# A change to a kernel

A Trainium2 kernel in Tile. Each change is traced through the code before it is run; then its result is given, and at the end why.

## The inputs

From the reference program:

~~~python
D_MODEL = 1024
BATCH = 1
SEQ = 256
DEPTH = 2
GRID_W = 64
CTX_LEN = 256
N_GROUPS = 4
GROUP_W = D_MODEL // 4
MIX_W = 4 * GROUP_W
SUB_W = GROUP_W // N_GROUPS
CHUNK = 128
POOL_WINDOWS = (2, 4, 8, 16)
MLA_HEADS = 4
QK_NOPE = 64
QK_ROPE = 32
V_HEAD = 64
QK_HEAD = QK_NOPE + QK_ROPE
Q_LORA = 3 * D_MODEL // 16
KV_LORA = D_MODEL // 8
ROPE_BASE = 10000.0
Q_BLOCK = 128
D_FF = 7 * D_MODEL // 2
N_EXPERTS = 8
TOP_K = 2
N_ADA = 6
EPS = 1e-6
N_DENSE = (DEPTH + 1) // 2
N_MOE = DEPTH // 2
OFF_A = 0
OFF_B = OFF_A + 2 * GROUP_W
OFF_CQ = OFF_B + GROUP_W
OFF_CKV = OFF_CQ + Q_LORA
OFF_CKR = OFF_CKV + KV_LORA
OFF_D = OFF_CKR + QK_ROPE
IN_W = OFF_D + GROUP_W
kernel_name = 'hybrid_parallel_groups_dit_block'
_drawn_inputs = setup_inputs
def setup_inputs(seed: int = 0) -> dict:
    key = jax.random.key(seed)
    ks = iter(jax.random.split(key, 40))
    def nrm(shape, scale):
        return jax.random.normal(next(ks), shape, jnp.float32) * scale
    def gain(shape, noise=0.02):
        return 1.0 + nrm(shape, noise)
    D = D_MODEL
    return {
        'x': nrm((BATCH, SEQ, D), 1.0),
        'c': nrm((BATCH, D), 1.0),
        'ctx': nrm((BATCH, CTX_LEN, D), 1.0),
        'c_ctx': nrm((D,), 1.0),
        'ada_w': nrm((DEPTH, D, N_ADA * D), 0.5 * D ** -0.5),
        'ada_b': nrm((DEPTH, N_ADA * D), 0.02),
        'norm1_g': gain((DEPTH, D)),
        'w_in': nrm((DEPTH, D, IN_W), D ** -0.5),
        'gmlp_norm_g': gain((DEPTH, GROUP_W)),
        'spatial_w': nrm((DEPTH, N_GROUPS, CHUNK, CHUNK), CHUNK ** -0.5),
        'spatial_b': gain((DEPTH, N_GROUPS, CHUNK)),
        'pool_w': nrm((DEPTH, N_GROUPS, SUB_W, SUB_W), SUB_W ** -0.5),
        'pool_scale': gain((DEPTH, GROUP_W), 0.1),
        'q_norm_g': gain((DEPTH, Q_LORA)),
        'w_uq': nrm((DEPTH, Q_LORA, MLA_HEADS * QK_HEAD), Q_LORA ** -0.5),
        'kv_norm_g': gain((DEPTH, KV_LORA)),
        'w_ukv': nrm((DEPTH, KV_LORA, MLA_HEADS * (QK_NOPE + V_HEAD)), KV_LORA ** -0.5),
        'qk_q_g': gain((DEPTH, QK_HEAD)),
        'qk_k_g': gain((DEPTH, QK_HEAD)),
        'fourier_w': nrm((DEPTH, GROUP_W, GROUP_W), GROUP_W ** -0.5),
        'w_out': nrm((DEPTH, MIX_W, D), MIX_W ** -0.5),
        'norm2_g': gain((DEPTH, D)),
        'ffn_w_gate': nrm((N_DENSE, D, D_FF), D ** -0.5),
        'ffn_w_up': nrm((N_DENSE, D, D_FF), D ** -0.5),
        'ffn_w_down': nrm((N_DENSE, D_FF, D), D_FF ** -0.5),
        'router_w': nrm((N_MOE, D, N_EXPERTS), D ** -0.5),
        'moe_w_gate': nrm((N_MOE, N_EXPERTS, D, D_FF), D ** -0.5),
        'moe_w_up': nrm((N_MOE, N_EXPERTS, D, D_FF), D ** -0.5),
        'moe_w_down': nrm((N_MOE, N_EXPERTS, D_FF, D), D_FF ** -0.5),
    }
def setup_inputs(seed=0):
    import zlib
    import numpy as np
    out = dict(_drawn_inputs(seed))
    spreads = {}
    factors = {'ctx': 5.045,
     'norm1_g': 4.306,
     'gmlp_norm_g': 8.0,
     'spatial_b': 8.0,
     'pool_scale': 2.672,
     'q_norm_g': 8.0,
     'kv_norm_g': 8.0,
     'qk_q_g': 8.0,
     'qk_k_g': 8.0,
     'norm2_g': 3.465}
    for name, (base, spread) in spreads.items():
        noise = np.random.default_rng([zlib.crc32(name.encode()), seed]).standard_normal(out[name].shape)
        drawn = base * np.exp(spread * noise) if base else spread * noise
        out[name] = jnp.asarray(drawn.astype(out[name].dtype))
    for name, factor in factors.items():
        out[name] = (out[name] * factor).astype(out[name].dtype)
    return out
~~~

## The kernel

This version passes the check below. Parts that the changes do not touch are left out, as marked.

~~~python
from contextlib import ExitStack
import numpy as np
import concourse.bass as bass
import concourse.bacc as bacc
import concourse.tile as tile
from concourse import mybir
from concourse.bass_utils import run_bass_kernel_spmd
F32 = mybir.dt.float32
F32R = mybir.dt.float32r
I32 = mybir.dt.int32
AF = mybir.ActivationFunctionType
ALU = mybir.AluOpType
AX = mybir.AxisListType
PSUM = bass.MemoryType.PSUM
D = 1024
T = 256
KT = 8
FF = 3584
NCH = 14
NE = 8
EPS = 1e-6
SCALE = 96 ** -0.5
_o = 0
CST = {}
# ... lines 25 to 28 left out
NCST = _o
_o = 0
PRS = {}
# ... lines 32 to 34 left out
NPRS = _o
_o = 0
PRB = {}
# ... lines 38 to 41 left out
NPRB = _o
def _consts():
    c = np.zeros((128, NCST), np.float32)
    def put(n, a):
        c[:, CST[n][0]:CST[n][1]] = a
# ... lines 47 to 61 left out
    col = np.tile(np.arange(64, dtype=np.float32), 4)
# ... lines 63 to 80 left out
def _pt(v):
    return v.reshape(-1, 128).T
def _layout(i):
# ... lines 84 to 88 left out
    for l in range(2):
        s = np.zeros((128, NPRS), np.float32)
        b = np.zeros((128, NPRB), np.float32)
        def ps(n, v):
            s[:, PRS[n][0]:PRS[n][0] + v.shape[1]] = v
        def pb(n, v):
            b[:v.shape[0], PRB[n][0]:PRB[n][0] + v.shape[1]] = v
# ... lines 96 to 119 left out
        if l == 1:
            pb("rw", i["router_w"][0].reshape(8, 128, 8).transpose(1, 0, 2).reshape(128, 64))
        a[f"prs{l}"], a[f"prb{l}"] = s, b
        w = i["w_in"][l]
        z = np.zeros((1024, 32), np.float32)
        cols = [w[:, 960:1088], w[:, 896:960], w[:, 1088:1120], z, w[:, 0:256], w[:, 512:768], w[:, 256:512],
                w[:, 1120:1376]]
        cat = np.concatenate(cols, axis=1)
        wi = np.empty((5, 128, 2048), np.float32)
        cat = cat.reshape(8, 128, 5, 256)
        for u in range(5):
            c5 = cat[:, :, u]
            if u < 3:
                wi[u] = c5.reshape(8, 128, 2, 128).transpose(1, 2, 0, 3).reshape(128, 2048)
            else:
                wi[u] = c5.transpose(1, 0, 2).reshape(128, 2048)
        a[f"win{l}"] = wi
        a[f"wcq{l}"] = w[:, 768:896].reshape(8, 128, 128).transpose(1, 0, 2).reshape(128, 1024)
        w = i["w_out"][l]
        if l == 0:
            w = w.reshape(8, 128, 4, 2, 128).transpose(2, 1, 3, 0, 4)
        else:
            w = w.reshape(4, 2, 128, 1024)[[3, 0, 1, 2]].transpose(0, 2, 1, 3)
        a[f"wout{l}"] = w.reshape(4, 128, 2048)
    a["ada0"] = np.concatenate(
        [i["ada_w"][0][:, :2048].reshape(8, 128, 8, 256).transpose(2, 1, 0, 3).reshape(8, 128, 2048),
         i["ada_w"][0][:, 2048:].T.reshape(16, 2, 128, 1024).transpose(0, 2, 1, 3).reshape(16, 128, 2048)])
    a["ada1"] = i["ada_w"][1].T.reshape(24, 2, 128, 1024).transpose(0, 2, 1, 3).reshape(24, 128, 2048)
    def units(g, u, d, fm):
        n = g.shape[0]
        o = np.empty((n, NCH, 3, 128, 2048), np.float32)
        if fm:
            for q, w in enumerate((g, u)):
                w = w.reshape(n, 8, 128, NCH, 2, 128).transpose(0, 3, 2, 4, 1, 5)
                o[:, :, q] = w.reshape(n, NCH, 128, 2048)
        else:
            w = np.stack([g, u]).reshape(2, n, 2, 4, 128, NCH, 256).transpose(1, 5, 2, 4, 3, 0, 6)
            o[:, :, :2] = w.reshape(n, NCH, 2, 128, 2048)
        o[:, :, 2] = d.reshape(n, NCH, 2, 128, 1024).transpose(0, 1, 3, 2, 4).reshape(n, NCH, 128, 2048)
        return o.reshape(n * NCH * 3, 128, 2048)
    a["ffn"] = units(i["ffn_w_gate"], i["ffn_w_up"], i["ffn_w_down"], True)
    a["moe"] = units(i["moe_w_gate"][0], i["moe_w_up"][0], i["moe_w_down"][0], False)
    return {k: np.ascontiguousarray(v, dtype=np.float32) for k, v in a.items()}
def build(tc, I, out):
    nc = tc.nc
    V, S, G, PE = nc.vector, nc.scalar, nc.gpsimd, nc.tensor
    def pool(name, side=None, **kw):
        if kw.get("space") != bass.MemoryType.DRAM:
            kw["reuse_waits"] = "tile"
        st = ExitStack()
        return st.enter_context(tc.tile_pool(name=name, side=side, **kw)), st.close
    per, per_close = pool("per", bufs=1, side="left")
    sm, sm_close = pool("sm", bufs=4, side="left")
    wps = []
    turns = {"raw": 0, "split": 0, "unit": 0}
    def weights(name, nraw, nw):
        wps.append((*pool(name, bufs=2, side="left"), nraw, nw))
    def ring(kind):
        i = 2 if kind == "raw" else 3
        n = turns[kind] % sum(w[i] for w in wps)
        turns[kind] += 1
        for w in wps:
            if n < w[i]:
                return w[0], w[i]
            n -= w[i]
    more = []
    newest = []
    def raw_unit(src, n=2048):
        turns["unit"] += 1
        i = turns["unit"] % (len(more) + sum(w[2] for w in wps))
        if i < len(more):
            r = more[i]()
            if isinstance(r, list):
                for k, h in enumerate(r):
                    nc.sync.dma_start(h, src[:, k * 1024:k * 1024 + 1024])
                return r
        else:
            wp, bufs = ring("raw")
            r = wp.tile([128, n], F32, tag="raw", bufs=bufs, name="raw")
        newest[:] = [nc.sync.dma_start(r, src).ins]
        return r
    def split(r):
        wp, bufs = ring("split")
        hi = wp.tile([128, 1024], F32R, tag="wh", bufs=bufs, name="wh")
        S.activation(hi, r, AF.Copy)
        lo = wp.tile([128, 1024], F32R, tag="wl", bufs=bufs, name="wl")
        V.tensor_tensor(out=lo, in0=r, in1=hi.bitcast(F32), op=ALU.subtract)
        return hi, lo
    def halves(src, n=2048):
        r = raw_unit(src, n)
        return [split(h) for h in (r if isinstance(r, list) else [r[:, a:a + 1024] for a in range(0, n, 1024)])]
    def mm3(o, wh, wl, rh, rl, start, stop, **kw):
        PE.matmul(o, wh, rh, start=start, stop=False, **kw)
        PE.matmul(o, wh, rl, start=False, stop=False, **kw)
        PE.matmul(o, wl, rh, start=False, stop=stop, **kw)
    def hilo(hi, lo, src):
        S.activation(hi, src, AF.Copy)
        V.tensor_tensor(out=lo, in0=src, in1=hi.bitcast(F32), op=ALU.subtract)
    cst = per.tile([128, NCST], F32, name="cst")
    def C(n, a=0, b=None):
        lo, hi = CST[n]
        return cst[:, lo + a:hi if b is None else lo + b]
    cT = per.tile([128, 8, 2], F32, name="cT")
    xs = [per.tile([128, 8, 256], F32, name=f"x{s}") for s in range(2)]
    prs = [per.tile([128, NPRS], F32, name=f"prs{l}") for l in range(2)]
# ... lines 225 to 229 left out
    def load_prb(l):
        prb[l] = per.tile([128, NPRB], F32, tag="prb", name=f"prb{l}")
        nc.sync.dma_start(prb[l], I[f"prb{l}"])
    def ps_(l, n, a=0, w=1):
        return prs[l][:, PRS[n][0] + a:PRS[n][0] + a + w]
    def pb_(l, n):
        return prb[l][:, PRB[n][0]:PRB[n][1]]
    ident = C("ident")
    ones = C("ones")
    ada = [per.tile([128, 48, 2], F32, name=f"ada{l}") for l in range(2)]
    c32 = per.tile([128, 8, 32], F32, name="c32")
    V.memset(c32, 0.0)
    S.activation(c32[:, :, 0:2], cT, AF.Silu)
    def adav(l, j, kt, s):
        return ada[l][:, j * 8 + kt, s:s + 1]
    a8, a8_close = pool("a8", bufs=7, side="right")
    tp, tp_close, tq_close = {}, None, None
    NB = {}
    def temps(name, **bufs):
        nonlocal tp_close, tq_close
        if tp_close is not None:
            tp_close()
            tq_close()
        tq, tq_close = pool(name + "q", bufs=1, side="right")
        tm, tp_close = pool(name, bufs=1, side="right")
        NB.update(bufs)
        tp.update({k: tq if k in ("t1", "t2") else tm for k in bufs})
    def t8(name, dt=F32R, shape=(128, 8, 256)):
        return a8.tile(list(shape), dt, tag="a8", name=name)
    def tt(tag, name, shape, dt=F32):
        return tp[tag].tile(list(shape), dt, tag=tag, bufs=NB[tag], name=name)
    def t4(name, shape=(128, 4, 256)):
        return tt("t4", name, shape)
    def t3(name):
        return tt("t3", name, (128, 2, 4, 96))
    def t2(name, shape=(128, 2, 256), dt=F32):
        return tt("t2", name, shape, dt)
    def t1(name, shape=(128, 256)):
        return tt("t1", name, shape)
    def ta(name, shape=(128, 256)):
        return tt("ta", name, shape)
    def tb(name, shape=(128, 512)):
        return TB(name, shape)
    adaw = {}
    def ada0_load(u, tiles=None):
        if tiles is None:
            tiles = [raw_unit(I["ada0"][u])]
        else:
            n = 2048 // len(tiles)
            for i, t in enumerate(tiles):
                nc.sync.dma_start(t, I["ada0"][u][:, i * n:i * n + n])
        n = 2048 // len(tiles)
        return [t[:, a:a + 256] for t in tiles for a in range(0, n, 256)]
    def ada0_unit(u):
        r = adaw[u]
        ps = PS()
        for kt in range(8):
            j = kt % 4
            PE.matmul(ps[32 * j:32 * j + 32, :256], c32[:, kt, :], r[kt],
                      start=kt < 4, stop=kt >= 4, tile_position=(0, 32 * j))
        sb = ta("adasb")
        S.activation(sb, ps[:, :256], AF.Copy)
        for m in range(2):
            PE.matmul(ps[:, 256 + 2 * m:258 + 2 * m], sb[:, m * 128:m * 128 + 128], C("sel", 0, 2), start=True, stop=True)
        V.tensor_tensor(out=ada[0][:, 2 * u:2 * u + 2, :], in0=ps[:, 256:260].rearrange("p (m i) -> p m i", m=2),
                        in1=ps_(0, "adab", 2 * u, 2)[:, :, None].to_broadcast([128, 2, 2]), op=ALU.add)
    JUNK = ["jk"]
    def ada_cols(l, u, src, n):
        r = src.rearrange("p (m k) -> p m k", m=2)
        e = V if l == 0 else V
        for m in range(2):
            for i in range(n):
                j = r[:, m] if i == n - 1 else tt(JUNK[0], "junk", (128, 1024))
                e.scalar_tensor_tensor(j, r[:, m], 1.0, cb[0][:, i], op0=ALU.mult, op1=ALU.mult,
                                       accum_out=ada[l][:, 2 * u + m, i:i + 1])
        a = ada[l][:, 2 * u:2 * u + 2, :n]
        e.tensor_tensor(out=a, in0=a, in1=ps_(l, "adab", 2 * u, 2)[:, :, None].to_broadcast([128, 2, n]), op=ALU.add)
    def rstd(ss, n, dim):
        ms = sm.tile([128, 8], F32, tag="ms", name="ms")
        V.tensor_scalar(ms[:, :n], ss, 1.0 / dim, EPS, op0=ALU.mult, op1=ALU.add)
        r = sm.tile([128, 8], F32, tag="rs", bufs=8, name="rs")
        G.tensor_tensor(out=r[:, :n], in0=ms[:, :n], in1=C("neghalf", 0, n), op=ALU.pow)
        return r
    def stats(*ss):
        n = len(ss)
        ps = PS()
        for kt in range(8):
            j = kt % 4
            for i, s in enumerate(ss):
                sq = t1("sq")
                S.activation(sq, xs[s][:, kt], AF.Square)
                PE.matmul(ps[32 * j:32 * j + 32, i * 256:i * 256 + 256], ones.to_broadcast([128, 32]), sq, start=kt < 4 and i == 0,
                          stop=kt >= 4 and i == n - 1, tile_position=(0, 32 * j), skip_group_check=True)
        sb = t2("ssb", (128, 512))
        S.activation(sb[:, :n * 256], ps[:, :n * 256], AF.Copy)
        pt = PS()
        for t in range(2 * n):
            PE.matmul(pt[:, t:t + 1], sb[:, t * 128:t * 128 + 128], C("sel", 0, 1), start=True, stop=True)
        r = rstd(pt[:, :2 * n], 2 * n, D)
        R = []
        for i in range(n):
# ... lines 331 to 334 left out
            S.activation(R[i], pr[:, :256], AF.Copy)
        return R if n > 1 else R[0]
    def modulate(l, n, jsh, jsc, s, R, kts, hi, lo=None):
        a, w = kts[0], len(kts)
        g = sm.tile([128, 8], F32, tag="gs", bufs=4, name="gs")
        V.scalar_tensor_tensor(g[:, :w], ada[l][:, jsc * 8 + a:jsc * 8 + a + w, s], 1.0, ps_(l, n, a, w), op0=ALU.add,
                               op1=ALU.mult)
        for i, kt in enumerate(kts):
            t_ = t1("nm")
            V.scalar_tensor_tensor(t_, xs[s][:, kt], g[:, i:i + 1], R, op0=ALU.mult, op1=ALU.mult)
            sh = adav(l, jsh, kt, s)
            S.activation(hi[:, kt], t_, AF.Identity, bias=sh)
            if lo is not None:
                V.scalar_tensor_tensor(lo[:, kt], t_, sh, hi[:, kt].bitcast(F32), op0=ALU.add, op1=ALU.subtract)
    ALL = list(range(8))
    def fm(w, xhl, n=256, kts=range(8), ps=None):
        ps = PW() if ps is None else ps
        last = len(xhl) - 1
        for kt in kts:
            a = slice(kt * 128, kt * 128 + 128)
            for i, (xh, xl) in enumerate(xhl):
                mm3(ps[:, i * n:i * n + n], w[0][:, a], w[1][:, a], xh[:, kt], xl[:, kt], kt == 0 and i == 0,
                    kt == 7 and i == last, skip_group_check=True)
        return ps
    def tm(ws, xhl):
        pss = [PW() for _ in xhl]
        for hf in range(2):
            for (xh, xl), ps in zip(xhl, pss):
                for k in range(4):
                    kt = 4 * hf + k
                    a = slice(k * 256, k * 256 + 256)
                    for t in range(2):
                        q = slice(t * 128, t * 128 + 128)
                        mm3(ps[:, t * 256:t * 256 + 256], xh[:, kt, q], xl[:, kt, q], ws[hf][0][:, a], ws[hf][1][:, a],
                            kt == 0 and t == 0, kt == 7 and t == 1, skip_group_check=True)
        return pss
    class St:
        pass
    def kv_in(l, st, ps_ckv, ps_g1, c0):
        st.ckvg = ta("ckvg")
        S.activation(st.ckvg, ps_ckv[:, c0:c0 + 256], AF.Copy, scale=ps_(l, "kvg"))
        sq = ta("ckvs")
        S.activation(sq, ps_ckv[:, c0:c0 + 256], AF.Square)
        st.g1 = ta("g1")
        V.tensor_copy(st.g1[64:96], ps_g1[64:96, c0:c0 + 256])
        ss = PS()
# ... lines 381 to 389 left out
    def q_in1(l, st, ps_g1, c0):
        st.cq1s = ta("cq1s", (64, 256))
        S.activation(st.cq1s, ps_g1[:64, c0:c0 + 256], AF.Square)
        st.cq1g = ta("cq1g", (64, 256))
        V.tensor_scalar(st.cq1g, ps_g1[:64, c0:c0 + 256], ps_(l, "qg", 1)[:64], None, op0=ALU.mult)
    def q_in0(l, st, ps_cq, c0):
        sq = ta("cq0s")
        S.activation(sq, ps_cq[:, c0:c0 + 256], AF.Square)
        st.cq0g = ta("cq0g")
        S.activation(st.cq0g, ps_cq[:, c0:c0 + 256], AF.Copy, scale=ps_(l, "qg", 0))
        ss = PS()
        for t in range(2):
            PE.matmul(ss[:, t:t + 1], sq[:, t * 128:t * 128 + 128], ones, start=True, stop=False)
            PE.matmul(ss[:, t:t + 1], st.cq1s[:, t * 128:t * 128 + 128], ones[:64], start=False, stop=True)
        st.qr = rstd(ss[:, :2], 2, 192)
    def headnorm(z, g, rope):
# ... lines 406 to 408 left out
        ss = sm.tile([128, 8], F32, tag="hss", name="hss")
        V.tensor_reduce(out=ss, in_=sq, axis=AX.X, op=ALU.add)
        r = rstd(ss, 8, 96)
        V.tensor_tensor(out=zf, in0=zf, in1=r[:, :, None].to_broadcast([128, 8, 96]), op=ALU.mult)
        V.tensor_tensor(out=zf, in0=zf, in1=g[:, None, :].to_broadcast([128, 8, 96]), op=ALU.mult)
        if rope:
            for t in range(2):
# ... lines 416 to 419 left out
                s4 = si.rearrange("p (a b f) -> p a b f", a=2, b=2)
                w = ta("rp", (128, 4, 32))
                w4 = w.rearrange("p h (a b f) -> p h a b f", a=2, b=2)
                for b in range(2):
# ... lines 424 to 427 left out
    def head_t(z, name, scale=1.0):
        dst = t4(name, (96, 4, 256))
        for h2 in range(2):
            ps = PS()
            pv = ps.rearrange("p (h t) -> p h t", h=2)
            for h in range(2):
                for t in range(2):
                    PE.transpose(pv[:96, h, t * 128:t * 128 + 128], z[:, t, 2 * h2 + h, :], ident)
            S.activation(dst[:, 2 * h2:2 * h2 + 2, :], pv[:96], AF.Copy, scale=scale)
        return dst
    def kv_up(l, st, rope):
        r, k = st.kr, st.k
        st.v = tt("v", "v", (128, 2, 256))
        for t in range(2):
            ps = PS()
            PE.matmul(ps, st.ckvg[:, t * 128:t * 128 + 128], pb_(l, "wukv"), start=True, stop=True)
            S.activation(k[:, t, :, :64], ps[:, :256].rearrange("p (h d) -> p h d", h=4), AF.Copy,
                         scale=r[:, t:t + 1])
            V.tensor_scalar(st.v[:, t, :], ps[:, 256:], r[:, t:t + 1], None, op0=ALU.mult)
        headnorm(k, pb_(l, "gk"), rope)
        st.kT = head_t(k, "kT")
    def q_up(l, st, rope):
        r = st.qr
        q = t3("q")
        for t in range(2):
            ps = PS()
            PE.matmul(ps[:, :384], st.cq0g[:, t * 128:t * 128 + 128], pb_(l, "wuq0"), start=True, stop=False)
            PE.matmul(ps[:, :384], st.cq1g[:, t * 128:t * 128 + 128], pb_(l, "wuq1")[:64], start=False, stop=True)
            S.activation(q[:, t].rearrange("p h d -> p (h d)"), ps[:, :384], AF.Copy, scale=r[:, t:t + 1])
        headnorm(q, pb_(l, "gq"), rope)
        st.qT = head_t(q, "qT", SCALE)
    def attend(st, keys):
        nk = 2 * len(keys)
        pts = {}
        def soft(h, t):
            sc = PSC()
            for i, ks in enumerate(keys):
                PE.matmul(sc[:, i * 256:i * 256 + 256], st.qT[:, h, t * 128:t * 128 + 128], ks.kT[:, h, :],
                          start=True, stop=True)
            m = sm.tile([128, 6], F32, tag="mx", bufs=4, name="mx")
            V.tensor_reduce(out=m[:, 0:1], in_=sc[:, :nk * 128], axis=AX.X, op=ALU.max, negate=True)
            p = tb("p")
            S.activation(p[:, :nk * 128], sc[:, :nk * 128], AF.Exp, bias=m[:, 0:1], accum_out=m[:, 1:2])
            V.reciprocal(m[:, 2:3], m[:, 1:2])
            V.tensor_scalar(p[:, :nk * 128], p[:, :nk * 128], m[:, 2:3], None, op0=ALU.mult)
            tr = PTR()
            for k in range(nk):
                PE.transpose(tr[:, k * 128:k * 128 + 128], p[:, k * 128:k * 128 + 128], ident)
            pts[h] = tb("pt", (128, 4, 128))
            S.activation(pts[h][:, :nk], tr.rearrange("p (k q) -> p k q", k=4)[:, :nk], AF.Copy)
        def soft2(pr, t):
            sc = PSC()
            for j in range(2):
                PE.matmul(sc[:, j * 256:j * 256 + 256], st.qT[:, 2 * pr + j, t * 128:t * 128 + 128],
                          keys[0].kT[:, 2 * pr + j, :], start=True, stop=True)
            m = sm.tile([128, 6], F32, tag="mx", bufs=4, name="mx")
            V.tensor_reduce(out=m[:, 0:2], in_=sc.rearrange("p (j k) -> p j k", j=2), axis=AX.X, op=ALU.max,
                            negate=True)
            p = tb("p")
            for j in range(2):
                a = slice(j * 256, j * 256 + 256)
                S.activation(p[:, a], sc[:, a], AF.Exp, bias=m[:, j:j + 1], accum_out=m[:, 2 + j:3 + j])
            V.reciprocal(m[:, 4:6], m[:, 2:4])
            p2 = p.rearrange("p (j k) -> p j k", j=2)
            V.tensor_tensor(out=p2, in0=p2, in1=m[:, 4:6, None].to_broadcast([128, 2, 256]), op=ALU.mult)
            tr = PTR()
            for k in range(4):
                PE.transpose(tr[:, k * 128:k * 128 + 128], p[:, k * 128:k * 128 + 128], ident)
            pt = tb("pt", (128, 4, 128))
            S.activation(pt.rearrange("p k q -> p (k q)"), tr, AF.Copy)
            for j in range(2):
                pts[2 * pr + j] = pt[:, 2 * j:2 * j + 2]
        def mix(pr, t):
            o = PTR()
            for k in range(nk):
                v = keys[k // 2].v
                for j in range(2):
                    h = 2 * pr + j
                    PE.matmul(o[64 * j:64 * j + 64, :128], v[:, k % 2, h * 64:h * 64 + 64], pts[h][:, k, :],
                              start=k == 0, stop=k == nk - 1, tile_position=(0, 64 * j))
            q = slice(t * 128, t * 128 + 128)
            hilo(st.mh[:, 4 + pr, q], st.ml[:, 4 + pr, q], o[:, :128])
        steps = []
        for pr in range(2):
            for t in range(2):
                if nk == 2:
                    steps.append(lambda pr=pr, t=t: (soft2(pr, t), mix(pr, t)))
                    continue
                steps.append(lambda pr=pr, t=t: soft(2 * pr, t))
                steps.append(lambda pr=pr, t=t: (soft(2 * pr + 1, t), mix(pr, t)))
        return steps
    def pri(n, fs):
        def w(f):
            def run():
                with tc.high_priority(n):
                    f()
            return run
        return [w(f) for f in fs]
    def merge(a, b):
        i = j = 0
        while i < len(a) or j < len(b):
            if j >= len(b) or (i < len(a) and i * len(b) <= j * len(a)):
                a[i]()
                i += 1
            else:
                b[j]()
                j += 1
    def gate_mix(l, st):
        ss = sm.tile([128, 2], F32, tag="vss", name="vss")
        for t in range(2):
            S.activation(t1("vsq"), st.va[:, t], AF.Square, accum_out=ss[:, t:t + 1])
        r = rstd(ss, 2, 256)
        for t in range(2):
            V.tensor_scalar(st.va[:, t], st.va[:, t], r[:, t:t + 1], None, op0=ALU.mult)
        ws = pb_(l, "ws").rearrange("p (g t) -> p g t", g=4)
        bs = pb_(l, "bs").rearrange("p (b t) -> p b t", b=2)
        for b in range(2):
            ps = PS()
            for t in range(2):
                for j in range(2):
                    g = 2 * b + j
                    PE.matmul(ps[64 * j:64 * j + 64, t * 128:t * 128 + 128], st.va[:, t, g * 64:g * 64 + 64],
                              ws[:, g, :], start=True, stop=True, tile_position=(0, 64 * j))
            y = t1("ya", (128, 2, 128))
            V.scalar_tensor_tensor(y, ps[:, :256].rearrange("p (t c) -> p t c", t=2), ps_(l, "gmlp", b),
                                   bs[:, b, None, :].to_broadcast([128, 2, 128]), op0=ALU.mult, op1=ALU.add)
            yf = y.rearrange("p t c -> p (t c)")
            V.tensor_tensor(out=yf, in0=yf, in1=st.u[:, b], op=ALU.mult)
            hilo(st.mh[:, b], st.ml[:, b], yf)
    def pool_mix(l, st):
        z = st.z
        inv = C("invc").rearrange("p (b t) -> p b t", b=2)
        s2 = t2("s2", (128, 2, 272))
        s4 = t2("s4", (128, 2, 272))
        s8 = s2[:, 1]
        V.tensor_tensor(out=s2[:, :, 1:272], in0=z[:, :, 0:271], in1=z[:, :, 1:272], op=ALU.add)
        V.tensor_tensor(out=s4[:, :, 2:271], in0=s2[:, :, 1:270], in1=s2[:, :, 3:272], op=ALU.add)
        d = t2("df")
        V.tensor_tensor(out=d[:64, 0], in0=s2[:64, 0, 8:264], in1=inv[:64, 0], op=ALU.mult)
        V.tensor_tensor(out=d[64:, 0], in0=s4[64:, 0, 8:264], in1=inv[64:, 0], op=ALU.mult)
        V.tensor_tensor(out=s8[:, 4:269], in0=s4[:, 1, 2:267], in1=s4[:, 1, 6:271], op=ALU.add)
        V.tensor_tensor(out=d[64:, 1], in0=s8[64:, 4:260], in1=s8[64:, 12:268], op=ALU.add)
        V.tensor_tensor(out=d[64:, 1], in0=d[64:, 1], in1=inv[64:, 1], op=ALU.mult)
        V.tensor_tensor(out=d[:64, 1], in0=s8[:64, 8:264], in1=inv[:64, 1], op=ALU.mult)
        V.tensor_tensor(out=d, in0=d, in1=z[:, :, 8:264], op=ALU.subtract)
        wpl = pb_(l, "wp").rearrange("p (b d) -> p b d", b=2)
        for b in range(2):
            ps = PS()
            PE.matmul(ps[:, :256], wpl[:, b, :], d[:, b], start=True, stop=True)
            sc = ps_(l, "pscale", b)
            S.activation(st.mh[:, 2 + b], ps[:, :256], AF.Copy, scale=sc)
            V.scalar_tensor_tensor(st.ml[:, 2 + b], ps[:, :256], sc, st.mh[:, 2 + b].bitcast(F32), op0=ALU.mult,
                                   op1=ALU.subtract)
    def fourier_in(st, pz):
        zd = st.zd = t2("zd")
        z0 = t1("z0")
        S.activation(z0, pz[:, :256], AF.Copy)
        V.tensor_tensor(out=zd[:, 0], in0=z0, in1=pz[:, 256:], op=ALU.add)
        V.tensor_tensor(out=zd[:, 1], in0=z0, in1=pz[:, 256:], op=ALU.subtract)
    def fourier_mix(l, st):
        cs = C("cs256").rearrange("p (t f) -> p t f", t=2)
        y = t2("fy")
        for b in range(2):
            ps = PS()
            for t in range(2):
                PE.matmul(ps[:, t * 256:t * 256 + 256], st.zd[:, t, b * 128:b * 128 + 128], cs[:, t, :], start=True, stop=True)
            a = t2("fa", (128, 2, 128, 2))
            S.activation(a, ps.rearrange("p (r c j) -> p c j r", r=2, c=2), AF.Copy)
            p2 = PS()
            PE.matmul(p2[:, :256], C("c64"), a[:, 0].rearrange("p j r -> p (j r)"), start=True, stop=False)
            PE.matmul(p2[:, :256], C("s64"), a[:, 1].rearrange("p j r -> p (j r)"), start=False, stop=True)
            V.tensor_copy(y[:, b], p2[:, :256])
        wf = pb_(l, "wf").rearrange("p (k d) -> p k d", k=2)
        for b in range(2):
            ps = PS()
            for k in range(2):
                PE.matmul(ps[:, :256], wf[:, k, b * 128:b * 128 + 128], y[:, k], start=k == 0, stop=k == 1)
            hilo(st.mh[:, 6 + b], st.ml[:, 6 + b], ps[:, :256])
    def wout(l, s, st):
        def step(u):
            for m, w in enumerate(halves(I[f"wout{l}"][u])):
                d = 2 * u + m
                ps = PW()
                for kt in KORD:
                    a = slice(kt * 128, kt * 128 + 128)
                    mm3(ps[:, :256], w[0][:, a], w[1][:, a], st.mh[:, kt], st.ml[:, kt], kt == KORD[0], kt == KORD[-1])
                x = xs[s][:, d]
                V.scalar_tensor_tensor(x, ps[:, :256], adav(l, 2, d, s), x, op0=ALU.mult, op1=ALU.add)
        return [lambda u=u: step(u) for u in range(4)]
    KORD = [6, 7, 0, 1, 2, 3, 4, 5]
    def u_out(st, b, ps, c0):
        if b == 0:
            st.u = t2("u")
        S.activation(st.u[:, b], ps[:, c0:c0 + 256], AF.Gelu_apprx_tanh)
    def v_out(st, ps):
        st.va = t2("va")
        S.activation(st.va.rearrange("p t f -> p (t f)"), ps, AF.Gelu_apprx_tanh)
    def z_out(st, b, ps, c0):
        if b == 0:
            st.z = t2("z", (128, 2, 272))
            V.memset(st.z[:, :, 0:8], 0.0)
            V.memset(st.z[:, :, 264:272], 0.0)
        V.tensor_copy(st.z[:, b, 8:264], ps[:, c0:c0 + 256])
    def new_mix(st):
        st.mh, st.ml = t8("mh"), t8("ml")
    NPRE = 3
    temps("tp0", jk=1, t4=3, t3=3, t2=8, t1=3, ta=6, tb=3, v=2, R=2)
    TB = lambda name, shape: tt("tb", name, shape)
    weights("w0", 3, 3)
    pb, pb_close = pool("pb", bufs=2, space=PSUM)
    pq, pq_close = pool("pq0", bufs=1, space=PSUM)
    PB = lambda: pb.tile([128, 512], F32, tag="b", name="b")
    turn = [0]
    def PS():
        turn[0] += 1
        return PB() if turn[0] % 5 > 2 else pq.tile([128, 512], F32, tag="b0", bufs=3, name="b0")
    PSC = PTR = lambda: PS()
    PW = lambda: pq.tile([128, 512], F32, tag="w", bufs=3, name="w")
    x_, c_ = St(), St()
    for s in (0, 1):
        nc.sync.dma_start(xs[s], I["xT"][s])
    big = lambda: [t8("adaw", F32, (128, 2048))]
    adaw[0] = ada0_load(0, big())
    adaw[4] = ada0_load(4, big())
    rw0 = t8("rw0", F32, (128, 2048))
    nc.sync.dma_start(rw0, I["win0"][0])
    adaw[1] = ada0_load(1, [t4("adaw", (128, 1024)) for _ in range(2)])
    for u in (5, 2, 6):
        adaw[u] = ada0_load(u)
    adaw[3] = ada0_load(3, [t2("adaw", (128, 512)) for _ in range(4)])
    adaw[7] = ada0_load(7, [tt(k, "adaw", (128, 512)) for k in ("v", "v", "tb", "tb")])
    R = stats(0, 1)
    ada0_unit(0)
    ada0_unit(4)
    xhl = [(t8("xh0"), t8("xl0")), (t8("xh1"), t8("xl1"))]
    for a in range(4):
        if a:
            with tc.high_priority():
                ada0_unit(a)
                ada0_unit(4 + a)
        for s in (1, 0):
            modulate(0, "n1g", 0, 1, s, R[s], [2 * a, 2 * a + 1], *xhl[s])
        if a == 0:
            ws = [split(rw0[:, 0:1024]), split(rw0[:, 1024:2048])]
            pckv, pg1 = PW(), PW()
        fm(ws[0], xhl, kts=[2 * a, 2 * a + 1], ps=pckv)
        fm(ws[1], xhl, kts=[2 * a, 2 * a + 1], ps=pg1)
    nc.sync.dma_start(cst[:, early:], I["cst"][:, early:])
    load_prb(0)
    def w0_u():
        for b, w in enumerate(halves(I["win0"][1])):
            ps = fm(w, xhl)
            u_out(x_, b, ps, 0)
            u_out(c_, b, ps, 256)
    def w0_v():
        pv = tm(halves(I["win0"][3]), xhl)
        v_out(x_, pv[0])
        v_out(c_, pv[1])
    def w0_z():
        pz = [fm(w, xhl) for w in halves(I["win0"][2])]
        for st, c0 in ((x_, 0), (c_, 256)):
            for b in range(2):
                z_out(st, b, pz[b], c0)
    def w0_d():
        pd = tm(halves(I["win0"][4]), xhl)
        fourier_in(x_, pd[0])
        fourier_in(c_, pd[1])
    kv_in(0, c_, pckv, pg1, 256)
    kv_in(0, x_, pckv, pg1, 0)
    kv_up(0, c_, False)
    for st, c0 in ((x_, 0), (c_, 256)):
        q_in1(0, st, pg1, c0)
    pcq = fm(halves(I["wcq0"], 1024)[0], xhl)
    kv_up(0, x_, True)
    q_in0(0, x_, pcq, 0)
    q_in0(0, c_, pcq, 256)
    q_up(0, x_, True)
    cb = []
    def cast_c():
        cb[:] = [t8("cb", F32, (128, 2, 1024))]
        for i in range(2):
            for k4 in range(2):
                ps = PS()
                for k in range(4):
                    PE.transpose(ps[:, k * 128:k * 128 + 128],
                                 c32[:, k4 * 4 + k, i:i + 1].to_broadcast([128, 128]), ident)
                S.activation(cb[0][:, i, k4 * 512:k4 * 512 + 512], ps, AF.Copy)
    cast_c()
    new_mix(x_)
    ada0s = lambda *us: lambda: [ada_cols(0, u, raw_unit(I["ada0"][u]), 2) for u in us]
    merge(pri(1000, attend(x_, [x_, c_])),
          [ada0s(8, 9), w0_v, w0_u, ada0s(10, 11), lambda: gate_mix(0, x_), w0_z, w0_d, lambda: fourier_mix(0, x_),
           ada0s(12, 13), ada0s(16, 17, 18, 19), lambda: q_up(0, c_, False), ada0s(14, 15), lambda: pool_mix(0, x_)])
    new_mix(c_)
    w_ = wout(0, 0, x_)
    merge([lambda: fourier_mix(0, c_), w_[0], lambda: gate_mix(0, c_)] + w_[1:] + [lambda: pool_mix(0, c_)],
          attend(c_, [c_]))
    fhl = (t8("fh"), t8("fl"))
    modulate(0, "n2g", 3, 4, 0, stats(0), ALL, *fhl)
    for f in wout(0, 1, c_):
        f()
    PS = PB
    pq_close()
    JUNK[0] = "t4"
    temps("tp1", t4=3, t3=2, t2=6, t1=3, ta=5, v=2, R=1)
    rx, rx_close = pool("rx", bufs=1, side="left")
    def ada_raw(src):
        r = rx.tile([128, 2048], F32, tag="rx", bufs=1, name="rx")
        nc.sync.dma_start(r, src)
        return r
    nc.sync.dma_start(prs[1], I["prs1"])
    pq, pq_close = pool("pq1", bufs=1, space=PSUM)
    PW = lambda: pq.tile([128, 512], F32, tag="gu", bufs=2, name="gu")
    fp, fp_close = pool("fp", bufs=2, side="right")
    def ada1_unit(u):
        ada_cols(1, u, (raw_unit if u > 14 else ada_raw)(I["ada1"][u]), 2 if u < 8 else 1)
    def ffn(s, fhl, extra):
        fh, fl = fhl
        acc = [pq.tile([128, 512], F32, tag=f"acc{i}", name=f"acc{i}") for i in range(4)]
        def down(c, hh, hl):
            for m, wd in enumerate(halves(I["ffn"][3 * c + 2])):
                for d in range(8):
                    a = slice(d * 128, d * 128 + 128)
                    o = acc[d // 2][:, (d % 2) * 256:(d % 2) * 256 + 256]
                    last = c == NCH - 1 and m == 1
                    first = c == 0 and m == 0 and d % 2 == 0
                    mm3(o, wd[0][:, a], wd[1][:, a], hh[m], hl[m], first, last and d % 2 == 1,
                        skip_group_check=True)
        prev = None
        for c in range(NCH):
            for f in extra.get(c, []):
                f()
            rg = raw_unit(I["ffn"][3 * c])
            ru = raw_unit(I["ffn"][3 * c + 1])
            hh, hl = [], []
            for m in range(2):
                ps = pq.tile([128, 512], F32, tag="gu", bufs=2, name="gu")
# ... lines 765 to 769 left out
                g = fp.tile([128, 256], F32, tag="sg", name="sg")
                S.activation(g, ps[:, :256], AF.Silu)
                V.tensor_tensor(out=g, in0=g, in1=ps[:, 256:], op=ALU.mult)
                hh.append(fp.tile([128, 256], F32R, tag="hh", bufs=3, name="hh"))
                hl.append(fp.tile([128, 256], F32R, tag="hl", bufs=3, name="hl"))
# ... lines 775 to 784 left out
    def norm2_c():
        fc.extend((t8("fh"), t8("fl")))
        modulate(0, "n2g", 3, 4, 1, stats(1), ALL, *fc)
# ... lines 788 to 790 left out
    for u in range(4):
        ex0[3 + u].append(lambda u=u: ada_cols(0, 20 + u, ada_raw(I["ada0"][20 + u]), 2))
    for u in range(8):
        ex0[3 + u].append(lambda u=u: ada1_unit(u))
    ffn(0, fhl, ex0)
    load_prb(1)
    x1, c1 = St(), St()
    xhl = []
    def l1_norm():
        xhl.append((t8("xh"), t8("xl")))
        modulate(1, "n1g", 0, 1, 0, stats(0), ALL, *xhl[0])
    def l1_kv():
        new_mix(x1)
        ws = halves(I["win1"][0])
        pckv, pg1 = fm(ws[0], xhl), fm(ws[1], xhl)
        kv_in(1, x1, pckv, pg1, 0)
        q_in1(1, x1, pg1, 0)
        kv_up(1, x1, True)
    def l1_q():
        pcq = fm(halves(I["wcq1"], 1024)[0], xhl)
        q_in0(1, x1, pcq, 0)
        q_up(1, x1, True)
    def l1_f():
        fourier_in(x1, tm(halves(I["win1"][4]), xhl)[0])
        fourier_mix(1, x1)
    def l1_u():
        for b, w in enumerate(halves(I["win1"][1])):
            u_out(x1, b, fm(w, xhl), 0)
    def l1_v():
        v_out(x1, tm(halves(I["win1"][3]), xhl)[0])
        gate_mix(1, x1)
    def l1_z():
        for b, w in enumerate(halves(I["win1"][2])):
            z_out(x1, b, fm(w, xhl), 0)
        pool_mix(1, x1)
# ... lines 826 to 828 left out
    for u in range(8, 24):
        ex1[u - 10 if u > 11 else u - 8].append(lambda u=u: ada1_unit(u))
    ffn(1, tuple(fc), ex1)
    fp_close()
# ... lines 833 to 836 left out
    TB = lambda name, shape: te.tile(list(shape), F32, tag="tb", name=name)
    pq, pq_close = pool("pq2", bufs=1, space=PSUM)
    turn = [0]
    PSC = lambda: pq.tile([128, 512], F32, tag="s", bufs=2, name="s")
    PTR = lambda: pq.tile([128, 512], F32, tag="t", bufs=2, name="t")
    def PS():
        turn[0] += 1
        return PSC() if turn[0] % 2 else PTR()
    chain = PS
    fturn = [0]
    def fill():
        fturn[0] += 1
        i = fturn[0] % 4
        return pq.tile([128, 512], F32, tag=f"acc{i}", name=f"acc{i}")
    PW = fill
    def filler(f):
        def run():
            nonlocal PS
            PS = fill
            f()
            PS = chain
        return run
    chl = [tuple(t8(n, F32R, (128, 8, 258)) for n in ("xh", "xl"))]
    ch, cl = chl[0]
    gc = sm.tile([128, 8], F32, tag="gc", bufs=1, name="gc")
# ... lines 862 to 871 left out
    PW = chain
    pg1, pckv = fm(ws[1], chl, 258), fm(ws[0], chl, 258)
    PW = fill
    cc = [t1("cc") for _ in range(2)]
    for b, (ps, a, z) in enumerate(((pckv, 0, 128), (pg1, 64, 96))):
        V.tensor_tensor(out=cc[b][a:z], in0=ps[a:z, :256], in1=Rc[a:z], op=ALU.mult)
# ... lines 878 to 884 left out
    def wout1(u, m, kt):
        if not wacc:
            wacc.extend(pq.tile([128, 512], F32, tag=f"acc{i}", name=f"acc{i}") for i in range(4))
        if m == 0:
            wraw[u] = raw_unit(I["wout1"][u])
        w = split(wraw[u][:, m * 1024:m * 1024 + 1024])
        for d in range(8):
            a = slice(d * 128, d * 128 + 128)
            mm3(wacc[d // 2][:, (d % 2) * 256:(d % 2) * 256 + 256], w[0][:, a], w[1][:, a], x1.mh[:, kt],
                x1.ml[:, kt], kt == 6 and d % 2 == 0, kt == 5 and d % 2 == 1, skip_group_check=True)
    def masks(gm, slots, numbers="iota"):
        for t in range(2):
            for i, sl in enumerate(slots):
                j = V.tensor_scalar(gm[:, t, i], C(numbers), sl[t], None, op0=ALU.is_equal)
        return j.ins
    g2 = sm.tile([128, 8], F32, tag="g2", bufs=1, name="g2")
    V.scalar_tensor_tensor(g2, ada[1][:, 32:40, 0], 1.0, ps_(1, "n2g", 0, 8), op0=ALU.add, op1=ALU.mult)
    rw = pb_(1, "rw").rearrange("p (k e) -> p k e", k=8)
    V.tensor_tensor(out=c32[:, :, 0:8], in0=rw, in1=g2[:, :, None].to_broadcast([128, 8, 8]), op=ALU.mult)
    ps = fill()
    for kt in range(8):
        PE.matmul(ps[:, 0:8], adav(1, 3, kt, 0).to_broadcast([128, 128]), rw[:, kt], start=kt == 0, stop=kt == 7)
    shl = sm.tile([128, 8], F32, tag="shl", bufs=1, name="shl")
    V.tensor_copy(shl, ps[:, 0:8])
    spares = [t8("spare", F32, (128, 2048)) for _ in range(NPRE)]
    old = lambda: xs[1].rearrange("p k t -> p (k t)")
    old2 = lambda: prb[1][:, 1024:3072]
    old3 = lambda: [C("cs256", 0, 1024), prb[1][:, 0:1024]]
    first = {}
    for i in range(NPRE + 1):
        first[i] = old() if i == 2 else spares[i - (i > 2)]
        nc.sync.dma_start(first[i], I["moe"][i])
    merge(pri(300, attend(x1, [x1, c1])),
          [lambda u=u, m=m, k=k: wout1(u, m, k)
           for u, m, k in ((0, 0, 6), (0, 1, 7), (1, 0, 0), (1, 1, 1), (2, 0, 2), (2, 1, 3), (3, 0, 4))])
    wout1(3, 1, 5)
    PW = PS
# ... lines 922 to 926 left out
    NHT = 4
    ps = PS()
    for d in range(8):
        x = xs[0][:, d]
        xlast = V.scalar_tensor_tensor(x, wacc[d // 2][:, (d % 2) * 256:(d % 2) * 256 + 256], adav(1, 2, d, 0), x,
                                       op0=ALU.mult, op1=ALU.add).ins
        sq = t1("sq")
        S.activation(sq, x, AF.Square)
        if d < NHT:
# ... lines 936 to 940 left out
        PE.matmul(o[:, 256:], c32[:, d, :], x, start=False, stop=d >= 4, tile_position=(0, 32 * j),
                  skip_group_check=True)
    sb = t2("ssb", (128, 512))
    sbi = S.activation(sb, ps, AF.Copy).ins
    ps = PS()
    for t in range(2):
        PE.matmul(ps[:, t:t + 1], sb[:, t * 128:t * 128 + 128], C("sel", 0, 1), start=True, stop=True)
    R = rstd(ps[:, :2], 2, D)
    pt = PS()
    for t in range(2):
        PE.matmul(pt[:, t * 8:8 + t * 8], sb[:, 256 + t * 128:384 + t * 128], C("sel"), start=True, stop=True)
    with tc.issue_after(sbi):
        for d in range(NHT, 8):
            S.activation(hT[:, d], xs[0][:, d], AF.Copy, scale=g2[:, d:d + 1])
    rt = sm.tile([128, 2, 16], F32, bufs=1, name="rt")
    L = sm.tile([128, 2, 8], F32, tag="L", bufs=1, name="L")
# ... lines 957 to 959 left out
    lb = L[:, :, :, None].to_broadcast([128, 2, 8, 8])
    gt = t1("gt", (128, 2, 8, 8))
    eq = t1("eq", (128, 2, 8, 8))
    V.tensor_tensor(out=gt, in0=la, in1=lb, op=ALU.is_gt)
    V.tensor_tensor(out=eq, in0=la, in1=lb, op=ALU.is_equal)
    lt8 = C("lt8").rearrange("p (e j) -> p e j", e=8)
    V.tensor_tensor(out=eq, in0=eq, in1=lt8[:, None].to_broadcast([128, 2, 8, 8]), op=ALU.mult)
    V.tensor_tensor(out=gt, in0=gt, in1=eq, op=ALU.add)
    gate, slot = rt[:, :, 0:8], rt[:, :, 8:16]
    sel = sm.tile([128, 2, 8], F32, tag="sel", bufs=1, name="sel")
    selr = sm.tile([128, 2, 8], F32, tag="selr", bufs=1, name="selr")
    V.tensor_reduce(out=sel, in_=gt, axis=AX.X, op=ALU.add)
    V.tensor_scalar(selr, sel, 1.5, None, op0=ALU.is_lt)
# ... lines 973 to 976 left out
    V.tensor_tensor(out=slot, in0=slot, in1=pp[:, :16].rearrange("p (t e) -> p t e", t=2), op=ALU.add)
# ... lines 978 to 980 left out
    for t in range(2):
        for k4 in range(2):
# ... lines 983 to 986 left out
            if k4:
                V.tensor_scalar(ht[:, t, a], ps, R[:, t:t + 1], None, op0=ALU.mult)
            else:
                S.activation(ht[:, t, a], ps, AF.Copy, scale=R[:, t:t + 1])
    NR = NE - 1
    cap = sm.tile([128, 8], F32, tag="cap", bufs=1, name="cap")
    slr = sm.tile([128, 4, NR], F32, tag="slr", bufs=1, name="slr")
    cnti = sm.tile([128, 2], I32, tag="cnti", bufs=1, name="cnti")
    ordi = sm.tile([128, NR], I32, tag="ordi", bufs=1, name="ordi")
    with tc.issue_after(last_mask):
        mxl = sm.tile([128, 2, 4], F32, tag="mxl", bufs=1, name="mxl")
        V.tensor_reduce(out=mxl[:, :, 0], in_=L, axis=AX.X, op=ALU.max)
        V.tensor_tensor(out=L, in0=L, in1=mxl[:, :, 0:1].to_broadcast([128, 2, 8]), op=ALU.subtract)
        S.activation(gate, L, AF.Exp)
        V.tensor_tensor(out=gate, in0=gate, in1=selr, op=ALU.mult)
        V.tensor_reduce(out=mxl[:, :, 1], in_=gate, axis=AX.X, op=ALU.add)
        V.reciprocal(mxl[:, :, 2], mxl[:, :, 1])
        V.tensor_tensor(out=gate, in0=gate, in1=mxl[:, :, 2:3].to_broadcast([128, 2, 8]), op=ALU.mult)
        cnt = sm.tile([128, 8], F32, tag="cnt", bufs=1, name="cnt")
# ... lines 1006 to 1011 left out
        cb = cnt[:, 1:8, None].to_broadcast(r3)
        rg = t1("rg", tuple(r3))
        re_ = t1("rq", tuple(r3))
        V.tensor_tensor(out=rg, in0=ca, in1=cb, op=ALU.is_gt)
        V.tensor_tensor(out=re_, in0=ca, in1=cb, op=ALU.is_equal)
        V.tensor_tensor(out=re_, in0=re_, in1=lt8[:, 1:8, 1:8], op=ALU.mult)
        V.tensor_tensor(out=rg, in0=rg, in1=re_, op=ALU.add)
        rk = sm.tile([128, NR], F32, tag="rk", bufs=1, name="rk")
        V.tensor_reduce(out=rk, in_=rg, axis=AX.X, op=ALU.add)
        pm = t1("pm", tuple(r3))
        V.tensor_tensor(out=pm, in0=rk[:, None, :].to_broadcast(r3), in1=C("iota", 0, NR)[:, :, None].to_broadcast(r3),
                        op=ALU.is_equal)
        V.tensor_tensor(out=rg, in0=pm, in1=C("iota", 1, 8)[:, None, :].to_broadcast(r3), op=ALU.mult)
        V.tensor_reduce(out=rk, in_=rg, axis=AX.X, op=ALU.add)
        V.tensor_copy(ordi, rk)
        r4 = [128, 4, NR, NR]
        pg = t1("pg", tuple(r4))
        V.tensor_tensor(out=pg, in0=rt.rearrange("p t (a e) -> p (t a) e", a=2)[:, :, None, 1:8].to_broadcast(r4),
                        in1=pm[:, None].to_broadcast(r4), op=ALU.mult)
        V.tensor_reduce(out=slr, in_=pg, axis=AX.X, op=ALU.add)
        V.memset(cap[:, 0:1], 128.0)
        V.tensor_scalar(cap[:, 1:8], pm[:, 0], 64.0, 64.0, op0=ALU.mult, op1=ALU.add)
        V.tensor_tensor(out=cnt, in0=cnt, in1=cap, op=ALU.subtract)
        cmx = sm.tile([128, 2], F32, tag="cmx", bufs=1, name="cmx")
        V.tensor_reduce(out=cmx[:, 0:1], in_=cnt, axis=AX.X, op=ALU.max)
# ... lines 1037 to 1041 left out
    def PS():
        turn[0] += 1
        return pq.tile([128, 512], F32, tag="tr", bufs=2, name="b") if turn[0] % 2 else pq.tile([128, 512], F32, tag="b", name="b")
    def slots_of(st, gm, gates):
        st.gT = gp.tile([128, 256], F32R, tag="gT", name="gT")
        st.g = sm.tile([128, 1], F32, tag="sg", bufs=8, name="sg")
        ps = PS()
        for t in range(2):
            PE.transpose(ps[:, t * 128:t * 128 + 128], gm[t], ident)
        for t in range(2):
            PE.matmul(ps[:, 256:257], gm[t], gates[t], start=t == 0, stop=t == 1)
        S.activation(st.gT, ps[:, :256], AF.Copy)
        V.tensor_copy(st.g, ps[:, 256:257])
    def gather(gm, kts, ps, n):
        for i, kt in enumerate(kts):
            for t in range(2):
                PE.matmul(ps[:, i * n:i * n + n], ht[:, t, kt * 128:kt * 128 + 128], gm[t], start=t == 0, stop=t == 1)
# ... lines 1059 to 1096 left out
    EARLY = 4
    def unit_at(e, u):
        if isinstance(e, int):
            return I["moe"][e * NCH * 3 + u]
        return I["moe"][bass.ds(e * (NCH * 3) + u, 1)].rearrange("a p f -> p (a f)")
# ... lines 1102 to 1114 left out
    def full(st, e):
        yd = []
        def down(c, g):
            if not yd:
                yd.extend(pq.tile([128, 512], F32, tag=f"yd{i}", name=f"yd{i}") for i in range(2))
            pt = pq.tile([128, 512], F32, tag="tr", bufs=2, name="tr")
# ... lines 1121 to 1131 left out
        def chunk(c):
            eh, el = st.e
            ps = pq.tile([128, 512], F32, tag="gu", bufs=2, name="gu")
            for hf in range(2):
                for k2, w in enumerate(split_unit(e, c * 3 + hf)):
                    for k in range(2):
                        kt = 4 * hf + 2 * k2 + k
                        a = slice(k * 512, k * 512 + 512)
                        mm3(ps, eh[:, kt], el[:, kt], w[0][:, a], w[1][:, a], kt == 0, kt == 7)
            g = t1("sg")
            S.activation(g, ps[:, :256], AF.Silu)
            V.tensor_tensor(out=g, in0=g, in1=ps[:, 256:], op=ALU.mult)
# ... lines 1144 to 1146 left out
            if c == NCH - 1:
# ... lines 1148 to 1154 left out
                scatter_full(st)
        return [lambda c=c: chunk(c) for c in range(NCH)]
    def add_to(d, ps):
        x = xs[0][:, d]
        V.scalar_tensor_tensor(x, ps, adav(1, 5, d, 0), x, op0=ALU.mult, op1=ALU.add)
    def scatter_full(st):
        for d2 in range(4):
            ps = PS()
            for j in range(2):
                d = 2 * d2 + j
                for p in range(2):
                    PE.matmul(ps[:, j * 256:j * 256 + 256], st.y[:, p, d * 128:d * 128 + 128], st.gT, start=p == 0,
                              stop=p == 1)
            for j in range(2):
                add_to(2 * d2 + j, ps[:, j * 256:j * 256 + 256])
    def small(st, e, last=False):
        yd = []
        def down(c, g):
            if not yd:
                yd.append(pq.tile([128, 512], F32, tag="ys", name="ys"))
            pt = pq.tile([128, 512], F32, tag="tr", bufs=2, name="tr")
            for m in range(2):
                PE.transpose(pt[:, m * 64:m * 64 + 64], g[64:, m * 128:m * 128 + 128], ident[64:, 64:])
            h = t1("hs", (128, 128))
            V.tensor_copy(h, pt[:, :128])
            r = raw_unit(unit_at(e, c * 3 + 2))
            rs = r if isinstance(r, list) else [r[:, 0:1024], r[:, 1024:2048]]
            for m in range(2):
                for q in range(2):
# ... lines 1184 to 1186 left out
        def chunk(c):
            ps = pq.tile([128, 512], F32, tag="gu", bufs=2, name="gu")
            for hf in range(2):
                r = raw_unit(unit_at(e, c * 3 + hf))
                rs = r if isinstance(r, list) else [r[:, 0:1024], r[:, 1024:2048]]
                for k in range(4):
                    kt = 4 * hf + k
                    for q in range(2):
                        a = (k % 2) * 512 + q * 256
                        PE.matmul(ps[64 * q:64 * q + 64, :256], st.e[:, kt], rs[k // 2][:, a:a + 256], start=kt == 0,
                                  stop=kt == 7, tile_position=(0, 64 * q))
            g = t1("sg")
            S.activation(g[64:], ps[:64, :256], AF.Silu)
            V.tensor_tensor(out=g[64:], in0=g[64:], in1=ps[64:, :256], op=ALU.mult)
# ... lines 1201 to 1229 left out
    A = full(st0, 0)
    HEAD = 4
# ... lines 1232 to 1238 left out
    A = A[HEAD:]
    for i in range(6 * NCH):
# ... lines 1241 to 1245 left out
        if i % NCH == 0:
            B = small(small_sts[i // NCH], order[i // NCH + 1], i // NCH == 5)
# ... lines 1248 to 1251 left out
    with tc.If(over > 512):
        rr = sm.tile([128, 2, 8, 4], F32, tag="rr", bufs=1, name="rr")
# ... lines 1254 to 1259 left out
        rd = dr.tile([8, 128, 8], F32, name="rd")
        nc.sync.dma_start(rd.rearrange("e p (n c) -> p n e c", n=2), rr)
        with tc.For_i(0, NE, 1) as ei:
            re = sm.tile([128, 8], F32, tag="re", bufs=2, name="re")
# ... lines 1264 to 1279 left out
def kernel(**inputs):
# ... lines 1281 to 1283 left out
    I = {}
    for k, a in arrays.items():
        I[k] = nc.dram_tensor(f"in_{k}", a.shape, F32, kind="ExternalInput").ap()
    out = nc.dram_tensor("out_0", (128, 8, 256), F32, kind="ExternalOutput").ap()
# ... lines 1288 to 1293 left out
~~~

## The check

Each version is built for the chip and then run in the instruction-level simulator with its race detector on. The run must end, and the outputs must be finite and agree with the reference within bounds. A version can fail by a data race, a semaphore race, a deadlock, NaN or inf, wrong values, a read of memory that it has not written, or a refusal by the build. The simulator fills memory that was never written with NaN and refuses most reads of bytes that still belong to an earlier tile. Tile gives a tile its slot at its first write; tiles of one tag take their slots in the order in which the code first writes them, while other ready work may be reordered; a deadlock over slots is found when the kernel is built.

## Change 1, to the kernel above

~~~diff
--- before.py
+++ after.py
@@ -296,7 +296,7 @@
     JUNK = ["jk"]
     def ada_cols(l, u, src, n):
         r = src.rearrange("p (m k) -> p m k", m=2)
-        e = V if l == 0 else V
+        e = G if l == 0 else V
         for m in range(2):
             for i in range(n):
                 j = r[:, m] if i == n - 1 else tt(JUNK[0], "junk", (128, 1024))
~~~

### Trace

1. The diff has one hunk with one line. In `ada_cols`, `e = V if l == 0 else V` becomes `e = G if l == 0 else V`. For `l == 0` two kinds of instruction move to the Pool engine: `e.scalar_tensor_tensor(..., accum_out=...)` and the closing `e.tensor_tensor(out=a, ...)`. Buffers touched are `raw` or `rx` tiles, the `jk`/`t4` junk tile, `cb[0]`, `ada[0]` and `prs[0]`. No shape, pool, tag or index changes.

2. Which calls take the new path? `ada0s` calls `ada_cols(0, u, raw_unit(I["ada0"][u]), 2)` for u from 8 to 19. The ffn extras call `ada_cols(0, 20 + u, ada_raw(I["ada0"][20 + u]), 2)` for u from 0 to 3. That is 16 calls with `n = 2`. `ada1_unit` passes `l = 1` and stays on Vector.

3. One call by hand, u = 8. `r` is [128, 2, 1024].
   - m=0, i=0: `j` is a junk tile, in1 is `cb[0][:, 0]`, and the sum goes to `ada[0][:, 16, 0:1]`.
   - m=0, i=1: `j = r[:, 0]` is written in place, and the sum goes to `ada[0][:, 16, 1:2]`.
   - m=1 does the same into column 17.

   The middle call, u = 15, writes columns 30 and 31. The last, u = 23, writes 46 and 47, inside the 48 of `ada[0]`. Indices hold.

4. Does Pool touch PSUM, which it cannot reach? `src` is an SBUF tile filled by DMA. `cb` comes from `cb[:] = [t8("cb", F32, (128, 2, 1024))]` in pool `a8`, with no PSUM space given. `ada`, `prs` and junk are SBUF too. This suspicion closes on those allocations.

5. Are the inputs written first? `cast_c()` fills both i rows of `cb[0]` in two halves of 512 before the first `ada0s` runs in `merge`. The name `cb` is rebound only much later, at `cb = cnt[:, 1:8, None]`, after every `ada_cols` call. The raw tile is written by its own DMA. Nothing is unwritten.

6. Is the chain ordered? The addition reads `ada[0]` columns that the accumulations wrote. The Trainium skill's GPSIMD page warns that consecutive Pool instructions are no barrier between cores, but here each partition reads only its own partition, so the same core does both. Tile also records the dependency through `accum_out`, and later Vector and Scalar readers through `adav` get cross-engine waits. The in-place `j = r[:, m]` is element for element, and the earlier i=0 read is on the same core and tracked. No race appears.

7. Can slots deadlock? The junk tag `jk` has `jk=1`: one tile is written, released, and first-written again in code order, now on Pool. `raw` slots are released after Pool instead of Vector. In the printed lines, Pool otherwise carries the `pow` in `rstd`. The Pool order that matters, such as `rstd` inside `gate_mix` after `ada0s(10, 11)`, has `ada_cols` waiting only on its DMA, `cb` and a junk slot released by earlier Pool work. After `temps("tp1", ...)` the junk tag is `t4` with 3 slots, whose earlier users ended with the attention. No cycle closes.

8. Is each instruction legal on Pool? The closing addition is a plain `tensor_tensor` on fp32 in SBUF. The kernel already issues `G.tensor_tensor` in `rstd`, and the skill's GPSIMD page names `tensor_tensor` as a Pool operation, so that one holds.

9. Is `scalar_tensor_tensor` with `accum_out` legal there? No other printed line issues it on `G`; every other `scalar_tensor_tensor` is on `V`. The skill describes the accumulator as part of the Vector datapath: an op that writes out its accumulator is the main instruction plus an accumulator read, and the vector engine holds the per-partition accumulator (Scalar has its own). For GPSIMD the documented elementwise path is a chunk loop with two read streams and one write stream, and no accumulator output is listed. The Trainium skill does not say outright that the form is refused, so this stays a strong suspicion.

10. If the form were accepted, would values differ? The sum is over 1024 fp32 products per partition. A changed summation order would move the result by rounding only, and that closes as harmless.

11. Weighing: addresses, ordering, slots and initialisation all hold. The sole exposed point is the accumulating three-operand instruction moved to Pool, which would be met at build, first at `ada0s(8, 9)`. Should the builder accept it, nothing else stands against a pass. The forecast leans to a refusal by the build, with considerable doubt.

Verdict before the run: the build refuses it (chance of passing: 42 in 100).

### Result

The version was refused by the build.

~~~text
ValueError: I-791: Engine Pool is invalid for TensorScalarPtr instruction. Must be DVE. A scalar_tensor_tensor runs only on the Vector engine (DVE), and the compiler refuses the program. Use nc.vector.scalar_tensor_tensor
  line 718, in build: merge(pri(1000, attend(x_, [x_, c_])),
  line 533, in merge: b[j]()
  line 717, in <lambda>: ada0s = lambda *us: lambda: [ada_cols(0, u, raw_unit(I["ada0"][u]), 2) for u in us]
  line 303, in ada_cols: e.scalar_tensor_tensor(j, r[:, m], 1.0, cb[0][:, i], op0=ALU.mult, op1=ALU.mult,
~~~

## Trying a fix

Step 9 found this fault: `e.scalar_tensor_tensor` in `ada_cols` reaches Pool through `e = G if l == 0 else V`, refused as I-791, which admits only DVE. The repair here supplies product and row sum without that form: Pool `tensor_tensor`, then a Scalar `accum_out`.

~~~diff
--- before.py
+++ after.py
@@ -301,6 +301,10 @@
             for i in range(n):
                 j = r[:, m] if i == n - 1 else tt(JUNK[0], "junk", (128, 1024))
-                e.scalar_tensor_tensor(j, r[:, m], 1.0, cb[0][:, i], op0=ALU.mult, op1=ALU.mult,
-                                       accum_out=ada[l][:, 2 * u + m, i:i + 1])
+                if l == 0:
+                    e.tensor_tensor(out=j, in0=r[:, m], in1=cb[0][:, i], op=ALU.mult)
+                    S.activation(j, j, AF.Identity, accum_out=ada[l][:, 2 * u + m, i:i + 1])
+                else:
+                    e.scalar_tensor_tensor(j, r[:, m], 1.0, cb[0][:, i], op0=ALU.mult, op1=ALU.mult,
+                                           accum_out=ada[l][:, 2 * u + m, i:i + 1])
         a = ada[l][:, 2 * u:2 * u + 2, :n]
         e.tensor_tensor(out=a, in0=a, in1=ps_(l, "adab", 2 * u, 2)[:, :, None].to_broadcast([128, 2, n]), op=ALU.add)
~~~

Pool now gets only `tensor_tensor`, a kind that `rstd` already issues there, and `ada1_unit` still uses Vector. Scalar adds each fp32 product row, as `gate_mix` does with `accum_out`. The one `jk` slot is now held until Scalar has read it, with no return dependency visible. New risks are `AF.Identity` with an accumulator and a slightly different sum order before the expert choice. Both look small, so a pass is likely. Chance of passing: 86 in 100.

The patched version passed the check.

The patch cures the fault: layer 0's products stay on Pool, their sums go to Scalar, and the check passes, though the patched version was not run on a chip. It gives up the fused product and sum, adding 64 Scalar activations and keeping junk and raw tiles until Scalar is done. Another place to mend is the call itself: `V.scalar_tensor_tensor` in its place, with `e` left as changed, would keep only the closing addition on Pool. No run tested that.

## Why change 1 failed

The deciding rule comes from the build's message: a `scalar_tensor_tensor` is accepted on the Vector engine alone. It concerns the engine and the instruction form, with or without `accum_out`. Before the change `e = V if l == 0 else V` gave Vector on both branches, which protected the call. The message raises no objection to the closing `e.tensor_tensor`, and the patched version builds with it on Pool.

On a chip. The build refuses this version, so no program exists and nothing reaches a chip.

The trace in hindsight. Step 9 decided it: it noticed that every other printed `scalar_tensor_tensor` is on `V`, and step 11 placed the refusal at `ada0s(8, 9)`, where the traceback fits. The reason given was off the mark: step 9 rested on the accumulator being part of the Vector datapath, while the message refuses any `scalar_tensor_tensor` on Pool. It was held as a strong suspicion, a guess about the builder, and the result settles that doubt. The changed program itself never ran, so steps 7 and 10 stay untested for it. The patched version, with Pool products and Scalar sums, met no deadlock and stayed within the bounds, which fits both steps without proving them. Recounted: 12 calls for u from 8 to 19 and 4 for 20 to 23 give 16, and columns 16 to 47 fit the 48 of `ada[0]`, so steps 2 and 3 hold.

To carry over. When a change moves an instruction to another engine, check that the instruction form itself is allowed there, one by one: here `scalar_tensor_tensor` is accepted only on Vector, with or without an accumulator output.
